# A change to a kernel

A Trainium2 kernel in raw Bass. Each change is traced through the code before it is run; then its result is given, and at the end why.

## The inputs

From the reference program:

~~~python
D_MODEL = 1024
BATCH = 1
SEQ = 512
DEPTH = 2
N_MIXERS = 2
N_LRU_LAYERS = (DEPTH + 1) // 2
N_FOX_LAYERS = DEPTH // 2
EPS = 1e-6
LRU_WIDTH = 1536
LRU_BLOCKS = 12
LRU_BLOCK_W = LRU_WIDTH // LRU_BLOCKS
CONV_WIDTH = 4
LRU_C = 8.0
FOX_HEADS = 16
FOX_HEAD_DIM = 64
FOX_WIDTH = FOX_HEADS * FOX_HEAD_DIM
Q_BLOCK = 128
NEG_INF = -1e30
D_CONV = D_MODEL
CONV_WIDTH_2 = 3
RET_HEADS = 4
RET_QK_DIM = 128
RET_V_DIM = 256
RET_QK = RET_HEADS * RET_QK_DIM
RET_V = RET_HEADS * RET_V_DIM
CHUNK = 128
ROPE_BASE = 10000.0
D_FF = 4 * D_MODEL
MAX_START = 1024
IN_SIZES = (D_CONV, D_CONV, D_CONV, RET_QK, RET_QK, RET_V, RET_V, D_MODEL, D_MODEL)
D_IN = 3 * D_CONV + 2 * RET_QK + 2 * RET_V + 2 * D_MODEL
_drawn_inputs = setup_inputs
def setup_inputs(seed=0):
    out = dict(first_inputs(seed))
    for name, value in second_inputs(seed + 1).items():
        if name != "x":
            out[name + "_2"] = value
    return out
def setup_inputs(seed=0):
    import zlib
    import numpy as np
    out = dict(_drawn_inputs(seed))
    spreads = {}
    factors = {'lru_ba': 8.0,
     'lru_bx': 8.0,
     'ret_norm_2': 7.135,
     'norm_final_2': 8.05,
     'norm_mlp_2': 3.457}
    for name, (base, spread) in spreads.items():
        noise = np.random.default_rng([zlib.crc32(name.encode()), seed]).standard_normal(out[name].shape)
        drawn = base * np.exp(spread * noise) if base else spread * noise
        out[name] = __import__('jax').numpy.asarray(drawn.astype(out[name].dtype))
    for name, factor in factors.items():
        out[name] = (out[name] * factor).astype(out[name].dtype)
    return out
~~~

## The kernel

This version passes the check below. Parts that the changes do not touch are left out, as marked.

~~~python
import math
from contextlib import ExitStack
import numpy as np
import concourse.bass as bass
from concourse import mybir
from concourse.alu_op_type import AluOpType as ALU
F32 = mybir.dt.float32
F32R = mybir.dt.float32r
BF16 = mybir.dt.bfloat16
I32 = mybir.dt.int32
ACT = mybir.ActivationFunctionType
AX_X = mybir.AxisListType.X
# ... lines 13 to 36 left out
CW = KT * 512
RING = 4
# ... lines 39 to 79 left out
class Step:
    def __init__(self, kind, chunks=0, turns=0, incs=None, **args):
        self.kind, self.chunks, self.turns, self.args = kind, chunks, turns, args
# ... lines 83 to 85 left out
        self.name, self.value, self.body = name, value, body
SPLIT = {"a_hi": 4, "a_lo": 4}
INCS = {
    "prep": {}, "rates": {}, "enter": {},
    "norm": {"a_hi": DT // 2, "a_lo": DT // 2, "act_out": DT // 2, "vec": DT // 2},
# ... lines 91 to 98 left out
    "residual": {},
# ... lines 100 to 106 left out
    "fold": {"act_out": DT, "vec": DT, "a_hi": DT // 2, "a_lo": DT // 2},
    "trig": {"act_out": 3, "vec": 23},
# ... lines 109 to 120 left out
    "up": {"act_out": 4, **SPLIT},
    "mix": {"act_out": DT // 2, "sums": 12, "mixes": 2},
    "final": {"act_out": 1, "vec": 1},
}
SEVEN_INCS = {"up": {"vec": 4, "act_out": 2}, "cc": {"vec": 3}, "cu": {"vec": 8}, "ga": {"vec": 6}, "residual": {"vec": 4}}
STATS = {"stats": 1, "sumsq_read": 1, "vec": 1}
TOKEN_COLUMNS = ("forget", "qk")
def schedule():
    def s(kind, chunks=0, turns=0, stats=False, **args):
        incs = dict(INCS[kind])
        if stats:
            for k, v in STATS.items():
# ... lines 133 to 135 left out
        if "at" in args:
            incs = {"vec": 2, "a_hi": 2, "a_lo": 2}
# ... lines 138 to 140 left out
            incs = {"act_out": DT // 2, "vec": 2}
        if kind == "fox_gate" and args["part"] == "open":
            incs = {}
        if kind == "v" and args["to"] == "ret":
            incs = {"a_hi": TT}
        if args.get("rescale"):
            incs["vec"] = incs.get("vec", 0) + 1 + DT
        if args.get("seven"):
# ... lines 149 to 155 stand in the diff
        if args.get("scaled") and stats:
            incs["vec"] = incs.get("vec", 0) + DT + (1 if args.get("kept") else 0)
        if kind == "mix" and args.get("rest"):
            incs = {**incs, "sums": 16, "vec": 2}
        if args.get("mixing"):
            incs = {**incs, "sums": 4 + bool(args.get("ymix")) if kind == "up" else 0, "mixes": 2}
        return Step(kind, chunks, turns, incs, stats=stats, **args)
    def norm(gain):
        return [s("norm", gain=gain, part=0), s("norm", gain=gain, part=1)]
    def open_and_close(kind, *between, chunks=4, stats=False, **args):
# ... lines 166 to 168 left out
        return [opening, *between, s(kind, n, 1, stats, part="close", **args)]
    def last_product(chunks, k, gain, **args):
        first, second = norm(gain)
        return [s("residual", chunks, 1, k=k, j=0, **args), first,
                s("residual", chunks, 1, k=k, j=1, **args), second]
# ... lines 174 to 178 left out
    lru = [s("prep"), *norm(V_NG),
           *open_and_close("x", s("rates"), stats=True, b=0), s("taps", b=0),
# ... lines 181 to 185 left out
           *open_and_close("residual", g[4][1], k="lru", b=0, j=0), g[4][2], g[5][0],
           s("gate_mul", b=2, at=0, beside=True, exps=5),
           *open_and_close("residual", g[5][1], g[5][2], s("gate_mul", b=2, at=2), k="lru", b=0, j=1),
           *last_product(2, "lru", V_NG + DT, b=2)]
    for n, step in enumerate(lru):
        if step.args.get("beside") or step.args.get("ahead"):
            next(after for after in lru[n:] if after.chunks).args["led"] = True
# ... lines 193 to 196 left out
    fox = [s("forget", 1, 1, True),
           Bind("half", 0, [s("fq", 4, 1), s("log_sig"), *open_and_close("fk", s("cumulate")), *heads]),
           Bind("half", 1, [s("fq", 4, 1), s("fk", 4, 1), *heads]),
           *open_and_close("residual", s("trig"), k="y", j=0), s("fold", part=0),
           s("residual", 4, 1, k="y", j=1), s("fold", part=1)]
    def up():
        return [s("up", 0, 1, j=0, seven=True), s("up", 0, 1, j=1, seven=True)]
    def first_up():
        return [s("mix"), s("up", 4, 1, j=0, led=True, owing=True), s("up", 0, 1, j=1, seven=True, mixing=True, ymix=True)]
    def middle_up():
        return [s("up", 0, 1, j=0, seven=True), s("up", 0, 1, j=1, seven=True, ymix=True)]
    def down(stats=False, kept=False):
        return [s("residual", 4, 1, stats, k="y", j=0, scaled=True, ymix=True, kept=kept),
                s("residual", 0, 1, k="y", j=1, scaled=True, seven=True)]
    scores = [s("ret_scores", 0, 1, hh=0), s("ret_scores", 0, 1, hh=1)]
    outs = [s("ret_out", 0, 1)]
    v, g_, gb, turn = s("v", 4, 1, to="ret"), s("g", 4, 1), s("gb", 4, 1), s("ret_turn", 0, 1)
# ... lines 214 to 218 left out
    def rest(kept=False):
        def both(**args):
            return [s("cc", 0, 1, seven=True, **args), s("cu", 0, 1, seven=True)]
        return [Bind("half", 0, [*both(mixing=True), s("ga", 0, 1, seven=True), s("cb", 4, 1, owing=True)]),
                Bind("half", 1, [*both(), s("ga", 0, 1, seven=True), s("cb", 4, 1)]),
# ... lines 224 to 226 left out
    def last_quarter(*work):
        return Bind("quarter", QUARTERS - 1, [*up(), *work])
    first = Bind("layer", 0, [*retention(rescale=True), *rest(),
                              last_quarter(*last_product(4, "y", "next", scaled=True, exit=True))])
    last = Bind("layer", 1, [*retention(), *rest(kept=True),
                             last_quarter(s("residual", 4, 1, k="y", j=0, scaled=True), s("squares"),
                                          s("residual", 4, 1, k="y", j=1, apart=True, scaled=True))])
    items = lru + fox + [first, last, s("final")]
    working = [step for step, _ in flat(items) if step.chunks]
    for step, after in zip(working, working[1:]):
        if step.args.get("seven"):
            after.args["led"] = True
            step.args["paired"] = bool(after.args.get("seven"))
    return items
def flat(items, env=None):
    for item in items:
        if isinstance(item, Bind):
            yield from flat(item.body, {**(env or {}), item.name: item.value})
        else:
            yield item, {**(env or {}), **item.args}
class Chunks:
    def __init__(self, items):
        self.operand, self.groups, raw = [], 0, 0
        self.raw_slot, self.raw_loads, self.raw_free = [], [], []
        self.fourth_sums = []
# ... lines 252 to 260 left out
        steps = [(step.chunks, bool(step.args.get("seven"))) for step, _ in flat(items)]
        for chunks, seven in steps + [(AHEAD, False)]:
            if not seven:
                for _ in range(chunks):
                    self.operand.append((None, len(self.raw_slot), None))
                    free[load()] = len(self.operand)
                continue
            first, done = len(self.raw_slot), len(self.operand)
            slots = [load() for _ in range(4)]
            for slot, last in zip(slots, (T4, T3, B22, B21)):
                free[slot] = done + last + 1
            self.operand += [(place, first, self.groups) for place in SEVEN]
# ... lines 273 to 279 stand in the diff
    out["used"] = step.chunks if step.args.get("part") == "open" else max(step.chunks - 1, 0)
    out["halves"] = step.kind == "last_head"
    return out
def delta(item):
    if isinstance(item, Step):
        return step_delta(item)
    total = {k: 0 for k in COUNTED}
    for x in item.body:
        for k, v in delta(x).items():
            total[k] += v
    return total
class Tally:
    def __init__(self):
        self.fixed = {k: 0 for k in COUNTED}
# ... lines 294 to 297 left out
    def value(self, name, plus=0, times=1):
        return times * self.fixed[name] + plus
    def var(self, name):
        return next(v for n, v in reversed(self.loops) if n == name)
    def walk(self, items, emit):
        for item in items:
            if isinstance(item, Step):
                before = dict(self.fixed)
                emit(item)
                assert self.fixed == before
                for k, v in step_delta(item).items():
                    self.fixed[k] += v
                continue
            self.loops.append((item.name, item.value))
            self.walk(item.body, emit)
            self.loops.pop()
def build(nc, stream, xT, vecs, consts, positions, outT):
    steps = schedule()
    chunks = Chunks(steps)
    half_filled, first_chunk = set(), 0
    for item in steps:
        if isinstance(item, Step) and item.kind == "gates":
            half_filled.add(first_chunk)
        first_chunk += delta(item)["chunk"]
    assert stream.shape[0] == chunks.n_raw
    ctx = ExitStack()
    with ctx:
        def sb(name, shape, dt):
            return ctx.enter_context(nc.sbuf_tensor(name, shape, dt))
        def sem(name):
            return ctx.enter_context(nc.semaphore(name))
        x = sb("x", [P, DT, SEQ], F32)
        h_both_at = nc.sbuf_base
        h_both = sb("h_both", [P, 2, DT, SEQ], F32R)
# ... lines 332 to 336 left out
        w_raw = sb("w_raw", [P, RING, CW], F32)
# ... lines 338 to 373 left out
        def halves(row):
# ... lines 375 to 412 left out
        def mixed_part(step, part, n):
            if step.kind == "residual":
# ... lines 415 to 444 left out
        def y_sum(n):
            return (y_lo_raw[:, 8 * SEQ:10 * SEQ].rearrange("p (a b) -> p a b", a=DT // 2), h_raw[:, 1, 0:DT // 2, SEQ // 2:],
                    early, up_t[:, :, 0:SEQ // 2])[n]
# ... lines 448 to 481 left out
        def turned_bank(j):
            return bank[4 + j] if j < 3 else bank[6][:, 2 * P:3 * P]
        def xc_slot(b, n):
            return 4 * b + n
        def tri(j):
            start = sum(SEQ - P * i for i in range(j))
            return start, SEQ - P * j
# ... lines 489 to 494 stand in the diff
        x_in = [sem(f"x_in{k}") for k in range(DT)]
        decay_in = sem("decay_in")
        raw_loaded = [sem(f"raw_loaded{i}") for i in range(RING)]
        hi_ready = sem("hi_ready")
        lo_ready = sem("lo_ready")
        chunk_used = sem("chunk_used")
        bank_ready = sem("bank_ready")
        evacuated = sem("evacuated")
        a_hi = sem("a_hi")
        a_lo = sem("a_lo")
        act_out = sem("act_out")
        vec = sem("vec")
        stats_ready = sem("stats_ready")
        sumsq_read = sem("sumsq_read")
# ... lines 509 to 516 left out
        summed = sem("summed")
        mixed_hi = sem("mixed_hi")
        mixed_lo = sem("mixed_lo")
# ... lines 520 to 535 left out
        def used_columns(T, n):
            return CW // 2 if T.fixed["chunk"] + n in half_filled else CW
        def wait(eng, s, value):
            if not isinstance(value, int) or value > 0:
                eng.wait_ge(s, value)
        @block.sync
        def _(sp):
# ... lines 543 to 545 left out
            sp.dma_start(w_raw[:, 0, 0:CW // 2], stream[0, :, 0:CW // 2]).then_inc(raw_half, 16)
            load_x(1)
            sp.dma_start(w_raw[:, 0, CW // 2:CW], stream[0, :, CW // 2:CW]).then_inc(raw_loaded[0], 16)
            for c in range(1, RING):
                sp.dma_start(w_raw[:, c, :], stream[c, :, :]).then_inc(raw_loaded[c], 16)
# ... lines 551 to 555 left out
            for c in range(RING, chunks.n_raw):
                slot = chunks.raw_slot[c]
                sp.wait_ge(lo_ready, chunks.raw_free[c])
                sp.dma_start(w_raw[:, slot, :], stream[c, :, :]).then_inc(raw_loaded[slot], 16)
            for k in range(DT):
                sp.wait_ge(out_ready, k + 1)
                sp.dma_start(outT[k * P:(k + 1) * P, :], x[:, k, :]).then_inc(stored, 16)
            sp.wait_ge(stored, 16 * DT)
# ... lines 564 to 580 stand in the diff
            def begin_turn(plus=0):
                wait(pe, evacuated, T.value("turn", 4 * (plus - 1), 4))
                stats_bank_free()
                raw_sum_bank_free()
                return 4 * ((T.fixed["turn"] + plus) % 2)
            def stats_bank_free():
                if T.fresh_stats:
                    pe.wait_ge(sumsq_read, T.value("stats"))
# ... lines 589 to 601 left out
            def product(step, tile, ready=None, tokens_out=False):
# ... lines 603 to 605 left out
                for c in range(step.chunks):
                    slot = (T.fixed["chunk"] + c) % RING
                    if step.args["stats"] and c == step.chunks - 1:
# ... lines 609 to 615 left out
                    leading = T.fixed["chunk"] == 0 and c == 0
                    if leading:
                        first_tile()
                    else:
                        pe.wait_ge(lo_ready, T.value("chunk", c + 1))
# ... lines 621 to 623 left out
                    for kt in range(KT):
# ... lines 625 to 627 left out
                        if leading and kt == 1:
                            pe.wait_ge(lo_ready, 1)
# ... lines 630 to 661 left out
            def seven_products(step):
# ... lines 663 to 666 left out
                def of_quarter(k_half, t):
                    if step.kind == "residual":
# ... lines 669 to 676 left out
                for place, (to, tile, fresh, seeds, mix) in enumerate(plan):
                    slot = (T.fixed["chunk"] + place) % RING
                    pe.wait_ge(lo_ready, T.value("chunk", place + 1))
                    if mix is not None:
                        pe.wait_ge(mixed_lo, T.mark["ymix" if step.kind == "residual" else "mix"] + mix + 1)
                    if seeds:
                        pe.wait_ge(seeded, T.value("seeds", seeds))
# ... lines 684 to 705 left out
            def up(step):
# ... lines 707 to 720 left out
            def first_tile():
                pe.wait_ge(hi_half, 1)
                pe.wait_ge(a_hi, 1)
# ... lines 724 to 738 left out
            def h_ready(k):
                pe.wait_ge(a_lo, T.mark["h0" if k < DT // 2 else "h1"] + (k % (DT // 2) + 1))
# ... lines 741 to 752 left out
            def fox_gate(step):
                of_h(step)
                if step.args["part"] == "close":
                    pe.wait_ge(o_copied, T.value("halves", 0, HEADS // 4))
# ... lines 757 to 760 left out
            def gates(step):
# ... lines 762 to 764 left out
                pe.wait_ge(a_lo, T.mark["xc", b])
                pe.wait_ge(lo_ready, T.value("chunk", 1))
# ... lines 767 to 777 left out
            def of_y(step):
# ... lines 779 to 792 left out
                def ready(k):
                    if lru:
                        b, n = step.args["b"] + k // 4, k % 4
                        at = n - n % 2 if ("y", b, 2) in T.mark else 0
                        pe.wait_ge(a_lo, T.mark["y", b, at] + (n - at + 1))
                    elif step.args.get("scaled") and first:
                        pe.wait_ge(a_lo, T.mark["up", k // 4] + k % 4 + 1)
                    elif step.kind == "merge" and first:
                        pe.wait_ge(a_lo, T.mark["cb", k // 4] + k % 4 + 1)
                    elif first:
                        pe.wait_ge(a_lo, T.value("a_lo", k + 1 - n_k))
                product(step, lambda k: (y_hi[:, slot(k), :], y_lo[:, slot(k), :]), ready)
            def forget(step):
# ... lines 806 to 809 left out
                pe.wait_ge(lo_ready, T.value("chunk", 1))
# ... lines 811 to 819 left out
            def attention(step):
# ... lines 821 to 851 left out
                def value(pair, j):
                    for hh in (2 * pair, 2 * pair + 1):
                        rows = slice(HD * (hh % 2), HD * (hh % 2) + HD)
                        mm = pe.matmul(bank[7][rows, P * j:SEQ], v_tok[:, j, hh * HD:hh * HD + HD],
                                       probs_t(hh, j), start=j == 0, stop=j == TT - 1)
                    return mm
                def first_values(pair):
                    if pair:
                        pe.wait_ge(o_copied, T.value("halves", pair, HEADS // 4))
# ... lines 861 to 888 left out
            def ret_scores(step):
                hh = step.args["hh"]
                set_ = begin_turn()
                if hh == 0:
                    pe.wait_ge(a_lo, T.value("a_lo"))
# ... lines 894 to 900 left out
            def ret_out(step):
                set_ = begin_turn()
                pe.wait_ge(evacuated, T.value("turn", -4, 4))
                pe.wait_ge(a_lo, T.value("a_lo"))
# ... lines 905 to 924 left out
            def whole_norm(step):
                pe.wait_ge(evacuated, T.value("turn", -4, 4))
                sums, spread = norm_banks(T)
# ... lines 928 to 974 left out
        def _(act):
# ... lines 976 to 981 left out
            def round_raw(raw, made, slot, w):
# ... lines 983 to 986 left out
                A.activation(w_hi[:, slot, w], w_raw[:, chunks.raw_slot[raw], w], ACT.Copy).then_inc(hi_ready, 1)
            def split_ahead(step):
# ... lines 989 to 991 left out
                for n, slot in [next_slot(T)] if runs_ahead(step) else split_slots(T, step):
                    if n == RING - 1 and not opened:
                        wait(act, bank_ready, T.value("turn", 0, 4))
                    else:
                        act.wait_ge(chunk_used, T.value("used", n - RING + 1))
# ... lines 997 to 1001 left out
            def seven(step):
# ... lines 1003 to 1007 left out
                def products(n):
                    act.wait_ge(chunk_used, T.value("used", n))
# ... lines 1010 to 1013 left out
                def mixed_highs():
                    for n in (2, 3):
                        mixed_high(step, n, T.value("sums", 4 if step.kind == "up" else 0))
                def tiles_out(src, t):
                    if step.kind == "up":
# ... lines 1019 to 1022 left out
                def first_out():
                    if step.kind in ("cu", "residual"):
                        return
                    if step.args.get("ymix"):
                        act.wait_ge(summed, T.value("sums", step.incs["sums"]))
                    act.wait_ge(a_lo, T.value("a_lo"))
                    act.wait_ge(evacuated, before)
                    if step.kind != "up":
# ... lines 1031 to 1037 left out
                if step.kind == "up" and step.args.get("mixing"):
# ... lines 1039 to 1052 left out
                    A.activation(y_sum(0), up_t[:, :, SEQ // 2:], ACT.Copy).then_inc(act_out, 1)
                    act.wait_ge(act_out, T.value("act_out", 1))
                    first_out()
                else:
# ... lines 1057 to 1061 left out
                    if step.kind in ("up", "residual"):
# ... lines 1063 to 1071 left out
                    if step.args.get("ymix"):
                        A.activation(y_sum(0), up_t[:, :, SEQ // 2:], ACT.Copy).then_inc(act_out, 1)
# ... lines 1074 to 1086 left out
                if step.kind not in ("cu", "residual"):
                    tiles_out(sum_, slice(SEQ // 2, SEQ)).then_inc(evacuated, 3)
                outs, made, next_slot_ = T.value("act_out", 1 if step.args.get("ymix") else 0), T.value("vec"), (T.fixed["chunk"] + 10) % RING
# ... lines 1090 to 1109 left out
                rest = {"up": (last_highs, first_squares, first_highs), "ga": (None, sigmoids)}.get(step.kind, ())
                if step.args["paired"]:
                    owed.extend((next_chunk, *rest))
                else:
                    for part in (*rest[:1], next_chunk, *rest[1:]):
                        if part:
                            part()
            def mixed_high(step, n, sums):
                act.wait_ge(summed, sums)
                A.activation(mixed_part(step, 0, n), mixed_sum(step, n).rearrange("p (a b) -> p a b", a=DT // 2),
# ... lines 1120 to 1136 stand in the diff
                for k in range(DT // 2):
                    A.activation(early_of(step)[:, k, :], x[:, k, SEQ // 2:SEQ], ACT.Copy,
                                 scale=gain_column(step, k)).then_inc(act_out, 1)
                for n in range(2):
                    mixed_high(step, n, T.value("sums", 4 * n + 4))
            def join(step):
                late = step.args.get("beside") or step.kind in ("taps", "norm", "squares", "fold", "final")
                if T.fixed["turn"] == 0 and step.kind == "norm":
# ... lines 1145 to 1147 left out
                for s, name in ((vec, "vec"), (a_lo, "a_lo"), (act_out, "act_out"), (a_hi, "a_hi")):
# ... lines 1149 to 1151 left out
            def statistics(step):
                act.wait_ge(stats_ready, T.value("stats", 1))
# ... lines 1154 to 1157 left out
                squared = step.kind == "residual"
                A.activation(rms[:, :], bank[set_ + 3][:, :], ACT.Identity if squared else ACT.Sqrt, scale=1.0 / D,
                             bias=fold_eps if folded else eps_t[:, 0:1]).then_inc(sumsq_read, 1)
            def hi(n, src, slot):
                A.activation(y_hi[:, slot, :], src, ACT.Copy).then_inc(a_hi, 1)
# ... lines 1163 to 1171 left out
            def gain_column(step, k):
# ... lines 1173 to 1175 left out
                if not isinstance(g, int):
                    g = V_LAYER + {"next": L_COLS + L_MIX, "mlp": L_MLP}[g] + T.var("layer") * L_COLS
                return vec_t[:, g + k:g + k + 1]
            def norm(step):
# ... lines 1180 to 1182 left out
                if step.args["part"] == 1 and not isinstance(step.args["gain"], int):
# ... lines 1184 to 1186 left out
                    for i in range(DT // 2):
                        k = DT // 2 + i
                        A.activation(h_hi[:, k, :], x[:, k, :], ACT.Copy, scale=gain_column(step, k))\
                            .then_inc(a_hi, 1)
                    return
                for i in range(DT // 2):
                    k = step.args["part"] * DT // 2 + i
                    added(i)
                    A.activation(h_hi[:, k, :], x[:, k, :], ACT.Copy, scale=gain_column(step, k))\
                        .then_inc(a_hi, 1)
                    square(k, i)
            def first_norm(step):
                def h(k):
                    act.wait_ge(x_in[k], 16)
                    A.activation(h_hi[:, k, :], x[:, k, :], ACT.Copy, scale=gain_column(step, k))\
                        .then_inc(a_hi, 1)
                def chunk(c):
                    cols = slice(CW // 2 if c == 0 else 0, CW)
                    act.wait_ge(raw_loaded[c], 16)
                    A.activation(w_hi[:, c, cols], w_raw[:, c, cols], ACT.Copy).then_inc(hi_ready, 1)
                if step.args["part"] == 0:
                    h(0)
                    act.wait_ge(raw_half, 16)
                    A.activation(w_hi[:, 0, 0:CW // 2], w_raw[:, 0, 0:CW // 2], ACT.Copy).then_inc(hi_half, 1)
                    chunk(0)
                    h(1)
                    square(0, 0)
                    chunk(1)
# ... lines 1215 to 1218 left out
                    chunk(2)
# ... lines 1220 to 1310 left out
            def attention(step):
# ... lines 1312 to 1323 left out
                def copies(hh):
                    if hh >= 2:
                        act.wait_ge(o_begun, T.value("halves", hh // 2, HEADS // 4))
# ... lines 1327 to 1346 left out
            def fold(step):
                for i in range(DT // 2):
                    k = step.args["part"] * DT // 2 + i
                    added(i)
                    A.activation(h_hi[:, k, :], x[:, k, :], ACT.Copy, scale=fold_h[:, k:k + 1]).then_inc(a_hi, 1)
# ... lines 1352 to 1356 left out
            def residual(step):
# ... lines 1358 to 1363 left out
            def trig(step):
# ... lines 1365 to 1370 left out
            def qk_step(step):
# ... lines 1372 to 1380 left out
                for n in range(4):
                    act.wait_ge(vec, T.value("vec", vb + 2 + 2 * (n + 1)))
                    A.activation(qk_hi[:, n, :], qk[:, n, :], ACT.Copy).then_inc(a_hi, 1)
# ... lines 1384 to 1402 left out
            def ret_scores(step):
                hh = step.args["hh"]
                for j in range(TT):
                    at, n = tri(j)
                    act.wait_ge(evacuated, T.value("turn", j + 1, 4))
                    A.activation(st_hi[hh][:, at:at + n], st[:, hh, at:at + n], ACT.Copy).then_inc(a_hi, 1)
# ... lines 1409 to 1423 left out
            def up(step):
                set_ = 4 * (T.fixed["turn"] % 2)
                for n in range(4):
                    banks(n)
                    A.activation(halves(up_t[:, n, :]), in_order(bank[set_ + n][:, :]), ACT.Relu).then_inc(evacuated, 1)
# ... lines 1429 to 1459 left out
            def emit(step):
                if step.args.get("seven"):
                    seven(step)
                    return
                if step.kind == "residual" and step.args.get("ymix"):
                    y_highs(step)
                    if step.args["stats"]:
                        join(step)
                        statistics(step)
                    return
                split_ahead(step)
                if step.kind == "residual" and not step.args.get("apart"):
                    if step.args["stats"]:
                        join(step)
                        statistics(step)
                    return
                if step.kind == "cb":
                    cb_step(step)
                    return
                if step.kind in kinds and step.args.get("part") != "open":
                    join(step)
                    if step.args["stats"]:
                        statistics(step)
                    kinds[step.kind](step)
            T.walk(steps, emit)
        @block.vector
        def _(dve):
# ... lines 1487 to 1491 left out
            def remainder(n, slot):
                place, first, group = chunks.operand[T.fixed["chunk"] + n]
                raw = [w_raw[:, chunks.raw_slot[first + i], :] for i in range(1 if place is None else 4)]
                def loaded(i):
                    dve.wait_ge(raw_loaded[chunks.raw_slot[first + i]], 16 * chunks.raw_loads[first + i])
                if place == T1:
                    loaded(2)
                    dve.wait_ge(combined, 3 * group + 1)
                    V.tensor_tensor(raw[1], raw[2], raw[1], ALU.subtract).then_inc(combined, 1)
                w = slice(0, used_columns(T, n))
                src = raw[{B21: 3, T3: 1, B22: 2}.get(place, 0)]
                dve.wait_ge(hi_ready, T.value("chunk", n + 1))
                V.tensor_tensor(w_lo[:, slot, w], src[:, w], w_hi[:, slot, w].bitcast(F32),
                                ALU.subtract).then_inc(lo_ready, 1)
                if place == B11:
                    loaded(1)
                    dve.wait_ge(lo_ready, T.value("chunk", n + 1))
                    V.tensor_tensor(raw[0], raw[1], raw[0], ALU.subtract).then_inc(combined, 1)
                elif place == T1:
                    dve.wait_ge(lo_ready, T.value("chunk", n + 1))
                    V.tensor_tensor(raw[0], raw[0], raw[2], ALU.subtract).then_inc(combined, 1)
# ... lines 1513 to 1530 left out
            def evacuate(tile):
                for n in range(4):
                    banks(n)
                    V.tensor_tensor(halves(tile(n)), product_bank(n), halves(rms[:, :]), ALU.mult).then_inc(evacuated, 1)
            def split_lo(tile, slot, count=4):
                for n in range(count):
                    dve.wait_ge(a_hi, T.value("a_hi", n + 1))
                    V.tensor_tensor(y_lo[:, slot(n), :], tile(n), y_hi[:, slot(n), :].bitcast(F32),
                                    ALU.subtract).then_inc(a_lo, 1)
            def statistics(step):
                dve.wait_ge(sumsq_read, T.value("stats", 1))
                if step.args.get("scaled"):
                    dve.wait_ge(summed, T.value("sums"))
# ... lines 1544 to 1571 left out
            def first_norm(step):
# ... lines 1573 to 1576 left out
                def chunk(c):
                    cols = slice(CW // 2 if c == 0 else 0, CW)
                    dve.wait_ge(hi_ready, c + 1)
                    V.tensor_tensor(w_lo[:, c, cols], w_raw[:, c, cols], w_hi[:, c, cols].bitcast(F32),
                                    ALU.subtract).then_inc(lo_ready, 1)
# ... lines 1582 to 1627 left out
            def gain_column(step, k):
# ... lines 1629 to 1631 left out
                if not isinstance(g, int):
                    g = V_LAYER + {"next": L_COLS + L_MIX, "mlp": L_MLP}[g] + T.var("layer") * L_COLS
                return vec_t[:, g + k:g + k + 1]
            def lo_of_h(k, i, gain):
                dve.wait_ge(a_hi, T.value("a_hi", i + 1))
                V.scalar_tensor_tensor(out=h_lo[:, k, :], in0=x[:, k, :], scalar=gain,
                                       in1=h_hi[:, k, :].bitcast(F32), op0=ALU.mult,
                                       op1=ALU.subtract).then_inc(a_lo, 1)
# ... lines 1640 to 1647 left out
            def norm(step):
# ... lines 1649 to 1651 left out
                if step.args["part"] == 1 and not isinstance(step.args["gain"], int):
# ... lines 1653 to 1710 left out
            def residual(step):
                j = step.args["j"]
                if step.args.get("scaled"):
                    scaled_residual(step)
                    return
                for n in range(4):
                    banks(n)
                    x_n = halves(x[:, 4 * j + n, :])
                    V.tensor_tensor(x_n, product_bank(n), x_n, ALU.add).then_inc(evacuated, 1)
            def y_mix(step):
                late, sums = up_t[:, :, SEQ // 2:], T.value("sums")
# ... lines 1722 to 1727 stand in the diff
                dve.wait_ge(summed, sums)
# ... lines 1729 to 1740 stand in the diff
            def scaled_residual(step):
                j, counted = step.args["j"], 0
                added_at = {}
                def add(n):
                    nonlocal counted
                    banks(n)
                    x_n = halves(x[:, 4 * j + n, :])
                    out = V.tensor_tensor(x_n, product_bank(n), x_n, ALU.add)
# ... lines 1749 to 1825 left out
            def fq_step(step):
                for n in range(4):
                    banks(n)
                    V.scalar_tensor_tensor(out=halves(fq[:, n, :]), in0=product_bank(n), scalar=-HD ** -0.5,
                                           in1=halves(rms[:, :]), op0=ALU.mult, op1=ALU.mult).then_inc(evacuated, 1)
# ... lines 1831 to 1846 left out
            def attention(step):
# ... lines 1848 to 1867 left out
                def copies(hh):
                    if hh >= 3:
                        dve.wait_ge(o_ready, T.value("halves", (hh - 1) // 2, HEADS // 4))
                    dve.wait_ge(turned, heads(3, 3 * hh + 3))
                    V.tensor_copy(last_two(hh), bank[6][:, 0:3 * P]).then_inc(turned_vec, 1)
                def output(pair):
                    dve.wait_ge(o_ready, T.value("halves", pair + 1, HEADS // 4))
# ... lines 1875 to 1879 left out
                if step.kind == "last_head":
                    output(HEADS // 4 - 1)
                    dve.wait_ge(o_copied, T.value("halves", HEADS // 4, HEADS // 4))
# ... lines 1883 to 1922 left out
            def trig(step):
# ... lines 1924 to 1951 left out
            def qk_step(step):
# ... lines 1953 to 1956 left out
                for n in range(4):
                    acted(2 * n + 2)
                    V.tensor_tensor(swap[:, n % 2, :], swap[:, n % 2, :], sin_r, ALU.mult).then_inc(vec, 1)
                    V.tensor_tensor(halves(qk[:, n, :]), product_bank(n), halves(cos_r), ALU.mult).then_inc(evacuated, 1)
# ... lines 1961 to 1963 left out
                for n in range(4):
                    dve.wait_ge(a_hi, T.value("a_hi", n + 1))
                    V.tensor_tensor(qk_lo[:, n, :], qk[:, n, :], qk_hi[:, n, :].bitcast(F32), ALU.subtract)\
                        .then_inc(a_lo, 1)
            def ret_scores(step):
# ... lines 1969 to 1976 left out
                for j in range(TT):
                    at, n = tri(j)
                    dve.wait_ge(a_hi, T.value("a_hi", j + 1))
                    V.tensor_tensor(st_lo[:, hh, at:at + n], st[:, hh, at:at + n],
                                    st_hi[hh][:, at:at + n].bitcast(F32), ALU.subtract).then_inc(a_lo, 1)
            def v_step(step):
                if step.args["to"] == "fox":
                    return
                for t in range(TT):
                    dve.wait_ge(a_hi, T.value("a_hi", t + 1))
# ... lines 1987 to 2036 left out
            def ret_proj(step):
# ... lines 2038 to 2042 left out
                if step.args.get("rescale"):
# ... lines 2044 to 2046 left out
                    dve.wait_ge(summed, T.value("sums"))
# ... lines 2048 to 2050 left out
            def cb_step(step):
# ... lines 2052 to 2056 left out
                dve.wait_ge(a_lo, T.value("a_lo"))
# ... lines 2058 to 2083 left out
                def lows():
                    for n in range(4):
                        dve.wait_ge(a_hi, highs + n + 1)
                        V.tensor_tensor(y_lo[:, half * 4 + n, :], tiles[n], y_hi[:, half * 4 + n, :].bitcast(F32),
                                        ALU.subtract).then_inc(a_lo, 1)
# ... lines 2089 to 2104 left out
            def sums_of(n, step):
                after = {0: 0, 1: 4, 2: 0, 3: 8}[n]
                for k in range(DT // 2):
# ... lines 2108 to 2112 left out
                    elif after:
                        dve.wait_ge(summed, T.value("sums", after - 4 + k + 1))
                    V.scalar_tensor_tensor(out=mixed_k(step, n, k), in0=x[:, far + k, t], scalar=gain_column(step, far + k),
                                           in1=added, op0=ALU.mult, op1=op).then_inc(summed, 1)
            def mixed_low(step, n, sums, highs):
                dve.wait_ge(summed, sums)
# ... lines 2119 to 2139 left out
            def seven(step):
# ... lines 2141 to 2147 left out
                def low(n, count):
                    dve.wait_ge(a_hi, highs + count)
                    V.tensor_tensor(y_lo[:, slot + n, :], up_t[:, n, :], y_hi[:, slot + n, :].bitcast(F32),
                                    ALU.subtract).then_inc(a_lo, 1)
# ... lines 2152 to 2154 left out
                def halves_apart():
                    dve.wait_ge(vec, T.value("vec"))
                    dve.wait_ge(a_lo, T.value("a_lo"))
                    V.tensor_tensor(y_sum(2), up_t[:, :, 0:SEQ // 2], up_t[:, :, SEQ // 2:], ALU.subtract).then_inc(summed, 1)
# ... lines 2159 to 2189 left out
                dve.wait_ge(a_lo, T.value("a_lo"))
                dve.wait_ge(evacuated, T.value("turn", 0, 4))
                dve.wait_ge(vec, T.value("vec"))
                if kind == "cc":
                    if mixing:
                        dve.wait_ge(mixed_lo, T.value("mixes", 2))
                    V.memset(z_pad[:, :, 0:CONV2 - 1], 0.0).then_inc(vec, 1)
                if step.args.get("ymix"):
                    dve.wait_ge(summed, T.value("sums", step.incs["sums"]))
                    dve.wait_ge(act_out, T.value("act_out", 1))
                if kind == "residual":
# ... lines 2201 to 2203 left out
                    dve.wait_ge(chunk_used, T.value("used", 4))
                    onto(0, early_t, first, evacuated)
                    dve.wait_ge(seeded, T.value("seeds", 4))
# ... lines 2207 to 2210 left out
                    dve.wait_ge(chunk_used, T.value("used", 6))
# ... lines 2212 to 2218 left out
                if kind == "cu":
                    dve.wait_ge(chunk_used, T.value("used", 4))
# ... lines 2221 to 2224 left out
                dve.wait_ge(seeded, T.value("seeds", 4))
# ... lines 2226 to 2229 left out
                dve.wait_ge(chunk_used, T.value("used", 6))
# ... lines 2231 to 2273 left out
            def up(step):
                highs, slot = T.value("a_hi"), 4 * step.args["j"]
                def lows_of_all():
                    for i, n in enumerate(PART_ORDER):
                        dve.wait_ge(a_hi, highs + i + 1)
                        V.tensor_tensor(y_lo[:, slot + n, :], up_t[:, n, :], y_hi[:, slot + n, :].bitcast(F32),
                                        ALU.subtract).then_inc(a_lo, 1)
# ... lines 2281 to 2293 left out
            def emit(step):
                if step.args.get("seven"):
                    seven(step)
                    return
                if step.kind == "cb":
                    cb_step(step)
                    return
                if step.kind == "residual" and step.args.get("ymix"):
                    y_mix(step)
                    if step.args["stats"]:
                        join(step)
                        statistics(step)
                    residual(step)
                    return
                closing = step.args.get("part") == "close" and step.kind in ("x", "lru_gate", "residual")
                if step.chunks:
                    split_ahead(step, slice(0, -1 if closing else None))
                if step.kind in kinds and step.args.get("part") != "open":
                    join(step)
                    if step.args["stats"]:
                        statistics(step)
                    kinds[step.kind](step)
                if closing:
                    split_ahead(step, slice(-1, None))
# ... lines 2318 to 2330 left out
    for step, args in flat(schedule()):
        kind = step.kind
# ... lines 2333 to 2366 left out
        elif kind in ("fq", "fk", "fox_gate") or (kind == "v" and "layer" not in args):
# ... lines 2368 to 2373 left out
        elif kind in ("v", "g", "gb", "cc", "cu", "cb", "ga"):
# ... lines 2375 to 2429 left out
    args = [nc.dram_tensor(f"in_{k}", v.shape, mybir.dt.from_np(v.dtype), kind="ExternalInput").ap()
            for k, v in arrays.items()]
# ... lines 2432 to 2435 left out
~~~

## The check

Each version is built for the chip and then run in the instruction-level simulator with its race detector on. The run must end, and the outputs must be finite and agree with the reference within bounds. A version can fail by a data race, a semaphore race, a deadlock, NaN or inf, wrong values, a read of memory that it has not written, or a refusal by the build. The simulator fills memory that was never written with NaN and refuses most reads of bytes that still belong to an earlier tile.

## Change 1, to the kernel above

~~~diff
--- before.py
+++ after.py
@@ -149,7 +149,7 @@
             chunks = len(SEVEN)
             incs = {**incs, **SEVEN_INCS[kind], "seeds": 4}
         if args.get("ymix"):
-            more = {"sums": 1, "act_out": 1} if kind == "up" else {"sums": 3, "mixes": 4}
+            more = {"sums": 1, "act_out": 1} if kind == "up" else {"sums": 2, "mixes": 4, "y_fourths": 1}
             incs = {**incs, **{k: incs.get(k, 0) + v for k, v in more.items()}}
         if args.get("exit"):
             incs["vec"] = incs.get("vec", 0) + 4
@@ -273,7 +273,7 @@
             self.fourth_sums.append((done + T2 + 1, slots[0], first + 3))
             self.groups += 1
         self.n_raw = len(self.raw_slot)
-COUNTED = ("turn", "chunk", "used", "a_hi", "a_lo", "act_out", "vec", "stats", "sumsq_read", "halves", "seeds", "sums", "mixes")
+COUNTED = ("turn", "chunk", "used", "a_hi", "a_lo", "act_out", "vec", "stats", "sumsq_read", "halves", "seeds", "sums", "mixes", "y_fourths")
 def step_delta(step):
     out = {k: step.incs.get(k, 0) for k in COUNTED}
     out["turn"], out["chunk"] = step.turns, step.chunks
@@ -489,6 +489,7 @@
         inputs_in = sem("inputs_in")
         vecs_in = sem("vecs_in")
         fourth_in = sem("fourth_in")
+        y_fourth_in = sem("y_fourth_in")
         raw_half = sem("raw_half")
         hi_half = sem("hi_half")
         lo_half = sem("lo_half")
@@ -564,17 +565,23 @@
         @block.gpsimd
         def _(pool):
             T = Tally()
-            for item in steps:
-                if isinstance(item, Step) and item.kind == "trig":
+            fourth_sums = iter(chunks.fourth_sums)
+            def fourth_of_y():
+                pool.wait_ge(summed, T.value("sums", 2))
+                pool.dma_start(y_sum(3), y_sum(1), accum_op=ALU.add).then_inc(y_fourth_in, 16)
+            def emit(step):
+                if step.kind == "trig":
                     pool.wait_ge(o_copied, HEADS // 2)
                     pool.dma_start(decay, consts[:, K_DECAY:K_DECAY + RH * SEQ]
                                    .rearrange("p (a b) -> p a b", a=RH)).then_inc(decay_in, 16)
                     pool.dma_start(sin_t.bitcast(I32), positions.partition_broadcast(P)).then_inc(decay_in, 16)
-                for k, v in delta(item).items():
-                    T.fixed[k] += v
-            for third_done, slot, c in chunks.fourth_sums:
-                pool.wait_ge(lo_ready, third_done)
-                pool.dma_start(w_raw[:, slot, :], stream[c, :, :], accum_op=ALU.add).then_inc(fourth_in, 16)
+                if step.args.get("seven"):
+                    third_done, slot, c = next(fourth_sums)
+                    pool.wait_ge(lo_ready, third_done)
+                    pool.dma_start(w_raw[:, slot, :], stream[c, :, :], accum_op=ALU.add).then_inc(fourth_in, 16)
+                if step.kind == "residual" and step.args.get("ymix"):
+                    fourth_of_y()
+            T.walk(steps, emit)
         @block.tensor
         def _(pe):
             T = Tally()
@@ -1120,17 +1127,18 @@
                              ACT.Copy).then_inc(mixed_hi, 1)
             def y_highs(step):
                 def high(n):
-                    act.wait_ge(summed, T.value("sums", 3))
+                    act.wait_ge(summed, T.value("sums", 2))
+                    if n == 3:
+                        act.wait_ge(y_fourth_in, T.value("y_fourths", 16, 16))
                     if n == 0:
                         act.wait_ge(a_lo, T.value("a_lo"))
                     A.activation(y_part(0, n), y_sum(n), ACT.Copy).then_inc(mixed_hi, 1)
                 part_before[0] = None
                 for i, (n, slot) in enumerate(split_slots(T, step)):
                     high(i)
-                    if i == 2:
-                        high(3)
                     act.wait_ge(chunk_used, T.value("used", n - RING + 1))
                     round_ahead(n, slot)
+                high(3)
             def mix(step):
                 if in_rest(step):
                     act.wait_ge(vec, T.value("vec", 1))
@@ -1722,6 +1730,8 @@
                 ahead = list(split_slots(T, step))
                 def low(n):
                     dve.wait_ge(mixed_hi, T.value("mixes", n + 1))
+                    if n == 1:
+                        dve.wait_ge(y_fourth_in, T.value("y_fourths", 16, 16))
                     V.tensor_tensor(y_part(1, n), y_sum(n), y_part(0, n).bitcast(F32), ALU.subtract).then_inc(mixed_lo, 1)
                 dve.wait_ge(act_out, T.value("act_out"))
                 dve.wait_ge(a_lo, T.value("a_lo"))
@@ -1729,12 +1739,10 @@
                 V.tensor_tensor(y_sum(0), y_sum(0), late, ALU.add).then_inc(summed, 1)
                 V.tensor_tensor(y_sum(1), y_sum(2), late, ALU.subtract).then_inc(summed, 1)
                 dve.wait_ge(summed, sums + 2)
-                V.tensor_tensor(y_sum(3), y_sum(3), y_sum(1), ALU.add).then_inc(summed, 1)
-                dve.wait_ge(summed, sums + 3)
                 remainder(*ahead[0])
                 low(0)
+                remainder(*ahead[1])
                 low(1)
-                remainder(*ahead[1])
                 low(2)
                 remainder(*ahead[2])
                 low(3)
~~~

### Trace

1. Hunks in order.
 - `schedule`: a non-`up` `ymix` step counts 2 `sums` instead of 3, plus 1 `y_fourths`.
 - `COUNTED`: gains `y_fourths`.
 - Semaphores: gains `y_fourth_in`.
 - Pool block: walks the steps. It issues the decay loads at `trig`, one `w_raw` accumulate per `seven` step, and an SBUF accumulate `y_sum(3) += y_sum(1)` per `ymix` residual.
 - `y_highs`: waits for 2 sums, part 3 also waits `y_fourth_in`, and `high(3)` moves to the end.
 - `low` in `y_mix`: gains a `y_fourth_in` wait at n == 1.
 - `y_mix`: the VectorE third sum and its wait go, and `remainder(*ahead[1])` moves before `low(1)`.

2. Counts. The `ymix` non-`up` steps come from `down()`, namely `s("residual", 4, 1, ..., j=0, ymix=True)`. Each yields one pool DMA of +16. With f residuals before, `T.value("y_fourths", 16, 16)` is 16f+16: 16 on the first, 32 on the second, 16N on the last. `value` gives `times * fixed + plus`, which agrees. `step_delta` reads every name in `COUNTED` from `step.incs`, so `y_fourths` reaches `T.fixed` on every engine's tally. VectorE now increments `summed` twice in `y_mix`, and the table says 2.

3. Does any printed wait still expect a third sum? In `y_highs` it is now 2. `fourth_of_y` waits 2. `statistics` waits `T.value("sums")`, the count before the step. The seven steps use `step.incs["sums"]` or T.value forms whose base moved along. The body of `scaled_residual` is mostly left out, so nothing is claimed about it.

4. Pool order and the iterator. `Chunks` appends to `fourth_sums` once for each `seven` step of `flat(items)`, and `T.walk` visits the same steps in the same order, since each `Bind` body is walked once per item. `next(fourth_sums)` therefore matches one to one, without running dry. The AHEAD entries are `(AHEAD, False)` and add none. The trig step precedes the layers and no seven step precedes it, so its relative place is unchanged.

5. Can the pool queue block itself now? Around a quarter it holds: the fourth of up j=1 (waits `lo_ready`, `done+T2+1`, inside up's own seven chunks), then `fourth_of_y` (waits two sums), then the fourth of residual j=1. The residual j=0 is `led`, because a seven step precedes it. Up's chunks are hence all split before `y_mix`, and the first wait is met. The two sums need only `act_out`, `a_lo` and earlier `summed`, none of which depends on a later pool DMA. The third wait concerns chunks split no earlier than `y_mix`, after the two sums are issued. No cycle arises there.

6. Inside the step. The old `y_highs` issued `high(3)` at i == 2 and the count is 4 `mixes`, so `split_slots` gives three entries. Led, they fit n = 4, 5, 6 with waits used+1, +2, +3. ScalarE: high(0), round 4, high(1), round 5, high(2), round 6, high(3). VectorE: remainder 4, low 0, remainder 5, low 1, low 2, remainder 6, low 3. Remainder 5 needs round 5, which needs two released chunks; PE needs `lo_ready` for this step's own chunks, done already, and `a_lo` of the `up` tiles. Low 2 needs `mixed_hi` 3, issued before round 6. Low 3 needs high(3), which needs the DMA. The DMA waits only for the two sums issued at the top. Every wait has its producer ahead of it, even with `ahead[1]` moved forward.

7. Is the DMA ordered after all earlier accesses of its bytes? It reads `h_raw[:, 1, 0:DT // 2, SEQ // 2:]`, written by `V.tensor_tensor(y_sum(1), ...).then_inc(summed, 1)`, the second increment. It reads and writes `up_t[:, :, 0:SEQ // 2]`. VectorE passed `act_out`, `a_lo` and `summed` waits before its first sum. The `a_lo` waits cover the lows of `up_t`, each behind an `a_hi` wait, so the ScalarE reads precede too. `halves_apart` read `y_sum(3)` under a `summed` increment that the third wait covers. The pool wait on sums+2 inherits this order.

8. Are the readers after the DMA ordered? `high(3)` waits `y_fourth_in` at 16f+16, a full completion. The Trainium skill's DMA page says only the full 16 means all data landed, and that one semaphore shared by DMAs in flight can mislead. Here the next y DMA comes a quarter later, after both engines have waited for this one, so only one is in flight. `low(3)` reads `y_sum(3)` behind `low(1)`'s wait on the same engine and behind `mixed_hi` 4.

9. Could something overwrite `y_sum(1)` while the DMA reads it, given that high(0..2) and low(0) no longer wait for the third sum? Later VectorE work follows `low(1)`, which waits for the DMA; later ScalarE work follows `high(3)`. In between stand high(0..2), the rounds into `w_hi`, low(0) and remainders 4 and 5. `y_part` is not printed, but the old order already forbids an overlap: high(2) could run before low(1) read `y_sum(1)`, and low(0) came before it. Likewise high(0..2) could not land on `y_sum(3)`, still to be read by `high(3)`, nor could low(0). Rounds and remainders touch weight buffers. The wait at n == 1 looks misplaced, since `low(1)` only reads `y_sum(1)`, but a shared read is harmless and the wait protects later writers.

10. The removed `dve.wait_ge(summed, sums + 3)` published only the third sum. The kept wait for sums+2 covers y_sum(0) and y_sum(1), and `y_sum(2)` was written earlier under `summed`. ScalarE's `high(0)` keeps its `a_lo` wait.

11. DMA legality. Both sides are [128, 4, 256], with dim 0 the partitions and later steps inside the row. Accumulate is issued from GpSimd, as the Trainium skill's DMA page requires, and no PSUM is involved. The destination names each element once, so accumulation is well defined. Its warning about an accumulate beside another access of the same bytes is met by steps 7 and 9. The source is a distinct buffer. The declarations of `up_t` and `h_raw` are left out; a cast would be allowed on this queue anyway. Values: `y_sum(3) + y_sum(1)` is the same fp32 sum.

12. Weighing. No certain fault appears. The riskiest access is the unwaited overlap of the SBUF accumulate with high(0..2) and low(0). Step 9's old order speaks against a shared byte; `act.wait_ge(y_fourth_in, ...)` before part 3 and `dve.wait_ge(y_fourth_in, ...)` before `low(1)` cover only what comes after them. What remains is the unprinted body of `scaled_residual`. The forecast is a pass.

Verdict before the run: it passes the check (chance of passing: 84 in 100).

### Result

The version passed the check.

## Why change 1 passed

A near version failed with a data race:

~~~text
RaceCondition: Single-core race (core 0)
WRITE(h_both) without proper synchronization with prior op READ(h_raw_56) that updates y_fourth_in to 16, but this WRITE only waited on y_fourth_in >= 0. The prior op is SDMA packets on SWDGE queue 0 (qPoolDynamic) engines 0,1,2,3,4,5,6,7,8,9,10,11,12,13,14,15 (#9 on engine 0).
Prior Instruction I-887 :  PL DMACopy wait:S[summed]>=35 out=[dt.float32@arena_set:[[14348, 128], [512, 4], [1, 256]]] in=[dt.float32@h_raw_56_set+4352:[[8192, 128], [512, 4], [1, 256]]] queue=qPoolDynamic mode=Copy oob_is_err=True cce_op=AluOpType.add single_packet=False ant_dge_precooked=False  update:S[y_fourth_in]+=16
[cut]
~~~

From that version to this one:

~~~diff
--- before.py
+++ after.py
@@ -1731,4 +1731,6 @@
                 def low(n):
                     dve.wait_ge(mixed_hi, T.value("mixes", n + 1))
+                    if n == 1:
+                        dve.wait_ge(y_fourth_in, T.value("y_fourths", 16, 16))
                     V.tensor_tensor(y_part(1, n), y_sum(n), y_part(0, n).bitcast(F32), ALU.subtract).then_inc(mixed_lo, 1)
                 dve.wait_ge(act_out, T.value("act_out"))
@@ -1740,6 +1742,6 @@
                 remainder(*ahead[0])
                 low(0)
+                remainder(*ahead[1])
                 low(1)
-                remainder(*ahead[1])
                 low(2)
                 remainder(*ahead[2])
~~~

The weak place is the source of the new transfer. `pool.dma_start(y_sum(3), y_sum(1), accum_op=ALU.add)` still reads `y_sum(1)` after both engines have gone on. The old VectorE add was finished before `low(0)`; this transfer is not.

The near version differs only in `low`, which has no `y_fourth_in` wait, and in the place of `remainder(*ahead[1])`. Its message reports a WRITE(h_both) that waited on `y_fourth_in >= 0` against the transfer's READ(h_raw_56). The source pattern starts at 4352 = 4096 + 256 and has 4 rows of 256. That is `h_raw[:, 1, 0:DT // 2, SEQ // 2:]`, so the transfer reads `y_sum(1)`, and `h_raw` shares bytes with `h_both`.

The writer is cut off. It is likely `low(1)`, or `low(2)`, storing `y_part(1, n)`: `low(3)` waits for the `mixed_hi` of `high(3)`, which itself waits for the transfer.

Here `dve.wait_ge(y_fourth_in, T.value("y_fourths", 16, 16))` stands before the store of `low(1)`, so every later VectorE write follows the full 16. Moving the remainder ahead puts its work before that wait. ScalarE waits before `high(3)`. The Trainium skill's DMA page gives the rule that only the full increment means the data has landed. The race rule itself comes from the message.

On a chip. No chip run of this version is shown, and a pass in the simulator leaves that open.

The trace in hindsight. The forecast was right. Steps 8 and 9 decided it, by naming both `y_fourth_in` waits.

Step 9 is likely false in "looks misplaced, since `low(1)` only reads `y_sum(1)`". `low(1)` also stores `y_part(1, 1)`, and the near run shows a store into bytes the transfer reads. The repair adds a wait on VectorE alone, so the store is likely a VectorE one and the wait likely guards `low(1)` itself. Step 12 therefore ranks the overlap with high(0..2) and low(0) highest and misses this store.

Steps 5 and 6 rested on left-out lines: how `led` and `split_slots` place chunks, and n = 4, 5, 6. Step 9's account of `y_part` was inferred from the old order. The pass settles for the simulator the doubts about deadlock, `scaled_residual` and operand types; the message prints float32 on both sides.

To carry over: when an on-engine add becomes an asynchronous accumulating DMA, check its source as well as its destination: each later engine write that may alias the source needs the DMA's full completion first, including stores by instructions that seem only to read it.
